# A change to a kernel

A Trainium2 kernel in raw Bass. Each change is traced through the code before it is run; then its result is given, and at the end why.

## The inputs

From the reference program:

~~~python
D_MODEL = 1024
BATCH = 1
SEQ = 256
DEPTH = 2
HEAD_DIM = 64
Q_BLOCK = 128
A_HEADS = 4
A_QK = A_HEADS * 2 * HEAD_DIM
A_V = A_HEADS * 2 * HEAD_DIM
B_HEADS = 8
B_W = B_HEADS * HEAD_DIM
GRID_W = 64
NA_ROWS_MAX = 8
NA_COLS = 16
C_HEADS = 8
C_W = C_HEADS * HEAD_DIM
C_CONFIGS = ((128, 1), (512, 4), (2048, 16))
T5_BUCKETS = 32
T5_MAX_DIST = 1024
T5_HEADS = A_HEADS + C_HEADS
D_FF = 2816
N_BRANCH = 3
IN_SPLITS = [A_QK, A_QK, A_V, B_W, B_W, B_W, C_W, C_W, C_W]
IN_COLS = sum(IN_SPLITS) + N_BRANCH * D_MODEL
EPS = 1e-6
kernel_name = "hybrid_gated_diff_na_dilated_encoder"
_drawn_inputs = setup_inputs
def setup_inputs(seed: int = 0) -> dict:
    key = jax.random.key(seed)
    ks = jax.random.split(key, 26)
    nrm = lambda k, shape, s: jax.random.normal(k, shape, jnp.float32) * s
    gain = lambda k, shape: 1.0 + 0.05 * jax.random.normal(k, shape, jnp.float32)
    D = D_MODEL
    return {
        "x": nrm(ks[0], (BATCH, SEQ, D), 1.0),
        "g_ff1": gain(ks[1], (DEPTH, D)),
        "w1_ff1": nrm(ks[2], (DEPTH, D, D_FF), D ** -0.5),
        "w3_ff1": nrm(ks[3], (DEPTH, D, D_FF), D ** -0.5),
        "w2_ff1": nrm(ks[4], (DEPTH, D_FF, D), D_FF ** -0.5),
        "g_mix": gain(ks[5], (DEPTH, D)),
        "w_in": nrm(ks[6], (DEPTH, D, IN_COLS), D ** -0.5),
        "lam_q1": nrm(ks[7], (DEPTH, HEAD_DIM), 0.1),
        "lam_k1": nrm(ks[8], (DEPTH, HEAD_DIM), 0.1),
        "lam_q2": nrm(ks[9], (DEPTH, HEAD_DIM), 0.1),
        "lam_k2": nrm(ks[10], (DEPTH, HEAD_DIM), 0.1),
        "subln_g": gain(ks[11], (DEPTH, 2 * HEAD_DIM)),
        "na_rpb": nrm(ks[12], (DEPTH, B_HEADS, 2 * NA_ROWS_MAX - 1, 2 * NA_COLS - 1), 0.5),
        "t5_table": nrm(ks[13], (T5_BUCKETS, T5_HEADS), 0.5),
        "w_br_a": nrm(ks[14], (DEPTH, A_V, D), A_V ** -0.5),
        "w_br_b": nrm(ks[15], (DEPTH, B_W, D), B_W ** -0.5),
        "w_br_c": nrm(ks[16], (DEPTH, C_W, D), C_W ** -0.5),
        "w_o": nrm(ks[17], (DEPTH, D, D), D ** -0.5),
        "g_ff2": gain(ks[18], (DEPTH, D)),
        "w1_ff2": nrm(ks[19], (DEPTH, D, D_FF), D ** -0.5),
        "w3_ff2": nrm(ks[20], (DEPTH, D, D_FF), D ** -0.5),
        "w2_ff2": nrm(ks[21], (DEPTH, D_FF, D), D_FF ** -0.5),
        "g_final": gain(ks[22], (D,)),
    }
def setup_inputs(seed=0):
    import zlib
    import numpy as np
    out = dict(_drawn_inputs(seed))
    spreads = {}
    factors = {'lam_q2': 5.341}
    for name, (base, spread) in spreads.items():
        noise = np.random.default_rng([zlib.crc32(name.encode()), seed]).standard_normal(out[name].shape)
        drawn = base * np.exp(spread * noise) if base else spread * noise
        out[name] = __import__('jax').numpy.asarray(drawn.astype(out[name].dtype))
    for name, factor in factors.items():
        out[name] = (out[name] * factor).astype(out[name].dtype)
    return out
~~~

## The kernel

This version passes the check below. Parts that the changes do not touch are left out, as marked.

~~~python
from contextlib import ExitStack
import math
import concourse.bass as bass
from concourse import mybir
F32 = mybir.dt.float32
F32R = mybir.dt.float32r
ALU = mybir.AluOpType
ACT = mybir.ActivationFunctionType
P = 128
D = 1024
S = 256
DEPTH = 2
DFF = 2816
TILES = S // P
KC = D // P
FC = 256
CHUNKS = DFF // FC
DH = 64
HEADS_W = 512
BLK = HEADS_W // P
A_HEADS, B_HEADS, C_HEADS = 4, 8, 8
GRID_W, NA_COLS, NA_ROWS = 64, 16, 8
EPS = 1e-6
BIG = 1e30
BC, BB, BA = 0, 1, 2
UCOLS = 2048
SLOTS = 3
# ... lines 28 to 41 left out
PAIRS = 12
OT_AT = {4: [(BC, 0)], 6: [(BC, 1)], 9: [(BB, 0)], 10: [(BB, 1)], 14: [(BA, 0), (BA, 1)]}
G_FF1, G_MIX, G_FF2, G_NEXT, SUBLN, NEGLAM, NPAR = 0, 8, 16, 24, 32, 33, 34
T5_HEADS = A_HEADS + C_HEADS
GRID_H = S // GRID_W
assert (UNITS - U_WO - 1) % SLOTS == 0 and U_MIX % SLOTS == 0
RPB_ROWS, RPB_PITCH = TILES * GRID_H, 128
MASK_AT = [6 + 3 * j for j in range(DEPTH * BLK + 1)]
# ... lines 50 to 62 left out
def map_columns(ap, other=False):
    return bass.AP(ap.tensor, ap.offset + (DH if other else 0), [list(ap.ap[0]), [S - DH if other else S + DH, 2], [P, TILES], [1, DH]])
def bcast(ap, n):
    return bass.AP(ap.tensor, ap.offset, [list(ap.ap[0]), list(ap.ap[-1]), [0, n]])
def build(nc, x_in, stream, params_in, lam_in, g_final, t5_table, rpb, c_ident, c_mask, c_onehot, c_lncount, out):
    with ExitStack() as ctx:
        def sb(name, shape, dt=F32):
            return ctx.enter_context(nc.sbuf_tensor(name, shape, dt))
# ... lines 71 to 73 left out
        whi = sb("whi", [P, SLOTS, UCOLS], F32R)
        wlo = sb("wlo", [P, SLOTS, UCOLS], F32R)
        x = sb("x", [P, TILES, D])
        xT = sb("xT", [P, KC, 2, S], F32R)
        xTh, xTl = xT[:, :, 0, :], xT[:, :, 1, :]
        nat = sb("nat", [P, 4, 512])
        silu = sb("silu", [P, TILES, FC])
        pTa = silu
        h = sb("h", [P, TILES, FC])
        h_flat, silu_flat = (part[:, :, :].rearrange("p a b -> p (a b)") for part in (h, silu))
        rms_row, rms_diag = h[:, 0, :], h[:, 1, :]
        ones = silu[:, 0, 0:P]
        hTh = sb("hTh", [P, 2, S], F32R)
        hTl = sb("hTl", [P, 2, S], F32R)
        vh, vl = hTh, hTl
        hTh_last = sb("hTh_last", [P, 2, S], F32R)
        hTl_last = sb("hTl_last", [P, 2, S], F32R)
        qkT = sb("qkT", [P, 3, 2, BLK, S])
        pairh, pairl = hTh_last, hTl_last
        merged = qkT[:, BC, :, :, :].rearrange("p a b s -> p a (b s)")
        v = sb("v", [P, 3, TILES, HEADS_W])
        gate = sb("gate", [P, 2, TILES, D])
        bias = sb("bias", [P, 2, 2, TILES, S])
        sneg = sb("sneg", [P, 2, TILES, S])
        probs = sb("probs", [P, 2, TILES, S])
        pTh = sb("pTh", [P, 2, TILES, S], F32R)
        pTl = sb("pTl", [P, 2, TILES, S], F32R)
        o = sb("o", [P, TILES, HEADS_W])
        ff_row, ff_diag, ff_ones = o[:, 0, 0:S], o[:, 0, S:2 * S], o[:, 1, 0:P]
        oTh = sb("oTh", [P, BLK, S], F32R)
        oTl = sb("oTl", [P, BLK, S], F32R)
# ... lines 105 to 111 stand in the diff
        sumsq = sb("sumsq", [P, TILES])
        meansq = sb("meansq", [P, TILES])
        rstd = sb("rstd", [P, 3, TILES])
        negmax = sb("negmax", [P, 2, TILES])
        den = sb("den", [P, 2, TILES])
        warm_in = sneg[:, 0, 0, :].bitcast(mybir.dt.bfloat16)
# ... lines 118 to 130 left out
        bank = [ctx.enter_context(nc.psum_tensor(f"bank{i}", [P, 512], F32)) for i in range(8)]
        t5_rows = nc.dram_tensor("t5_rows", [T5_HEADS, 512], F32, kind="Internal").ap()
        masked = nc.dram_tensor("masked", [DEPTH * BLK, P, 2 * TILES * S], F32, kind="Internal").ap()
# ... lines 134 to 137 left out
        tail_done, tail_x, tail_square, tail_mean, tail_rstd, x_times_g, out0_ready, out1_early, out1_late = map(
            sem, ("tail_done", "tail_x", "tail_square", "tail_mean", "tail_rstd", "x_times_g", "out0_ready", "out1_early", "out1_late"))
        ident_landed, params_landed, const_landed, mask_landed, lam_landed, t5_stored, gfin_landed, out_stored = map(
            sem, ("ident_landed", "params_landed", "const_landed", "mask_landed", "lam_landed", "t5_stored", "gfin_landed", "out_stored"))
        bias_landed = [sem(f"bias_landed{i}") for i in range(2)]
        masked_stored = sem("masked_stored")
        half_done, unit_used, quarter_turned, h_turned, scores_ready, probs_turned, pv_done, o_turned, t5_product, y_done, row_product = map(
            sem, ("half_done", "unit_used", "quarter_turned", "h_turned", "scores_ready", "probs_turned",
# ... lines 146 to 155 left out
        ff_diag_ready, ff_row_product, ff_row_ready, ff_ones_set, half_copied, summed, a_scaled = map(
            sem, ("ff_diag_ready", "ff_row_product", "ff_row_ready", "ff_ones_set", "half_copied", "summed", "a_scaled"))
# ... lines 158 to 177 left out
        def n_summed(l, f, c, blk):
            return c * BLK + ((2 * l + f) * (CHUNKS - 1) * BLK - BLK + blk + 1)
# ... lines 180 to 185 left out
        def n_bias(l, s):
            per = {BC: 2, BB: 1, BA: 1}
            return 16 * DEPTH * BLK + l * (16 * sum(per[q // 4] for q in range(s % 2, PAIRS, 2))) + 16 * sum(per[q // 4] for q in range(s % 2, s + 1, 2))
# ... lines 189 to 195 left out
        def product_banks(j):
            first = 2 if j > PAIRS + 2 and j % 2 else 0
# ... lines 198 to 200 left out
        def _(sp):
# ... lines 202 to 206 left out
            def load_unmasked(j):
                l, blk, ring = j // BLK, j % BLK, j % 2
# ... lines 209 to 219 left out
            def load_bias(l, s):
                b, blk, ring = s // 4, s % 4, s % 2
                if b == BB:
                    sp.dma_start(bias[:, ring, :, :, :].rearrange("p m t k -> p (m t k)"), masked[l * BLK + blk, :, :]).then_inc(bias_landed[ring], 16)
# ... lines 224 to 228 left out
            def load_piece(u, k):
                cols = slice(k * 512, (k + 1) * 512)
                landed = raw_landed[slot_of(u)] if k == 3 else piece_landed[3 * u + k]
                sp.dma_start(raw[:, slot_of(u), cols], stream[u, :, cols]).then_inc(landed, 16)
# ... lines 233 to 245 left out
            for l in range(DEPTH):
                for u in range(3 if l == 0 else 1, U_MIX - 2):
                    load(l, u)
                    if l == 0 and u in MASK_AT:
# ... lines 250 to 252 left out
                        if j < DEPTH * BLK:
                            load_unmasked(j)
                sp.wait_ge(t5_stored, 16)
                sp.wait_ge(masked_stored, 16 * DEPTH * BLK)
# ... lines 257 to 269 left out
            sp.dma_start(out[0, P:S, 512:D], nat[:, 3, :]).then_inc(out_stored, 16)
            sp.wait_ge(out_stored, 48)
        @block.gpsimd
        def _(pool):
# ... lines 274 to 279 left out
            def inverse_rms(l, j):
                pool.wait_ge(meansq_ready, n_norm(l, j))
                pool.tensor_tensor(rstd[:, 0, :], meansq[:, :], minus_half[:, 0:TILES], ALU.pow).then_inc(pool_pow, 1)
                pool.wait_ge(pool_pow, n_norm(l, j))
                one = rstd[:, 0, :]
                both = bass.AP(one.tensor, one.offset, [list(one.ap[0]), [0, 2], [1, TILES]])
                pool.tensor_tensor(rstd[:, 1:3, :], both, factors[:, :, :], ALU.mult).then_inc(rstd_ready, 1)
# ... lines 287 to 292 left out
            pool.tensor_tensor(products, pairs[:, :, 0, :], pairs[:, :, 1, :], ALU.mult).then_inc(lam_step, 1)
            width, step = DH, 1
            while width > 1:
                width //= 2
                pool.wait_ge(lam_step, step)
                dst = products[:, :, 0:width] if width > 1 else lam_dot[:, :].rearrange("p (a d) -> p a d", d=1)
                pool.tensor_tensor(dst, products[:, :, 0:width], products[:, :, width:2 * width], ALU.add).then_inc(lam_step, 1)
# ... lines 300 to 303 left out
            for l in range(DEPTH):
                pool.wait_ge(lam_step, step)
                neglam = params[:, l, NEGLAM:NEGLAM + 1]
# ... lines 307 to 309 left out
                pool.tensor_scalar(neglam, neglam, -lam_init(l), None, ALU.add).then_inc(setup_done, 1)
                subln = params[:, l, SUBLN:SUBLN + 1]
                pool.tensor_scalar(subln, subln, 1.0 - lam_init(l), None, ALU.mult).then_inc(setup_done, 1)
            for l in range(DEPTH):
                if l:
                    inverse_rms(l, 0)
                if l == 0:
                    pool.wait_ge(mask_landed, 16)
                    for j in range(DEPTH * BLK):
                        pool.wait_ge(bias_landed[j % 2], 32 * (j // 2 + 1))
                        tiles = bias[:, j % 2, :, :, :].rearrange("p m t k -> p (m t) k")
                        every = bass.AP(mask[:, :].tensor, mask[:, :].offset, [list(mask[:, :].ap[0]), [0, 2 * TILES], [1, S]])
                        pool.tensor_tensor(tiles, tiles, every, ALU.add).then_inc(bias_masked, 1)
# ... lines 323 to 326 left out
                pool.wait_ge(a_mean, l + 1)
                pool.tensor_tensor(a_rstd[:, :], a_meansq[:, :], minus_half[:, :], ALU.pow).then_inc(a_rstd_ready, 1)
                inverse_rms(l, 2)
                pool.memset(ff_ones, 1.0).then_inc(ff_ones_set, 1)
            for t in range(TILES):
                pool.wait_ge(tail_mean, t + 1)
# ... lines 333 to 340 stand in the diff
                if l * UNITS + u >= DEPTH * UNITS:
                    return
                s = slot_of(u)
                act.wait_ge(unit_used, n_unit(l, before_in_slot(u), i) + CREDIT)
                act.wait_ge(raw_landed[s], n_landed(l, u, i))
                act.activation(whi[:, s, :], raw[:, s, :], ACT.Copy).then_inc(hi_ready, 1)
            def piece_to_hi(u, k):
                s, cols = slot_of(u), slice(k * 512, (k + 1) * 512)
                act.wait_ge(raw_landed[s] if k == 3 else piece_landed[3 * u + k], 16)
                act.activation(whi[:, s, cols], raw[:, s, cols], ACT.Copy).then_inc(hi_ready if k == 3 else piece_hi, 1)
            def quarter(l, inst, q):
                t, n = q % 2, q // 2
                dst = xTh[:, 4 * n:4 * n + 4, t * P:(t + 1) * P]
# ... lines 354 to 359 left out
                act.activation(dst, src.rearrange("p (a b) -> p a b", a=4), ACT.Copy).then_inc(quarter_hi, 1)
            def squares(l, inst):
                for t in range(TILES):
# ... lines 363 to 366 left out
                    act.activation((probs, sneg)[t][:, :, :, :].rearrange("p a b c -> p (a b c)"), x[:, t, :], ACT.Square,
                                   accum_out=sumsq[:, t:t + 1]).then_inc(squared, 1)
# ... lines 369 to 371 left out
            def h_to_hi(l, f, c, down_done=None):
# ... lines 373 to 375 left out
                act.activation((hTh_last if down_done is None else hTh)[:, :, :], h[:, :, :], ACT.Copy).then_inc(h_hi, 1)
            def first_silu(l, f, u):
                for t in range(TILES):
                    if t == 0:
                        act.wait_ge(half_done, n_unit(l, u))
                    else:
                        act.wait_ge(unit_used, n_unit(l, u) + CREDIT)
                    act.activation(silu[:, t, :], bank[t][:, 0:FC], ACT.Silu, scale=rstd[:, 0, t:t + 1]).then_inc(silu_done, 1)
            def copy_halves(l, f, c, u, i):
                for blk in range(BLK):
                    if blk == 0:
                        act.wait_ge(half_done, n_unit(l, u, i))
                    if blk == 2:
                        act.wait_ge(unit_used, n_unit(l, u, i) + CREDIT)
                        act.wait_ge(h_split, n_chunk(l, f, c - 1))
                    part = slice(blk % 2 * S, (blk % 2 + 1) * S)
                    act.activation((h_flat if blk >= 2 else silu_flat)[:, part], bank[4 + blk][:, S:2 * S], ACT.Copy).then_inc(half_copied, 1)
# ... lines 393 to 401 left out
            def later_quarters(l, inst, u):
# ... lines 403 to 412 left out
                else:
# ... lines 414 to 416 left out
                    to_hi(l, u)
            def ffn(l, f, u0, j, following):
                to_hi(l, u0 + 3)
                act.wait_ge(rstd_ready, n_norm(l, j))
                act.activation(warm[:, :], factors[:, 0, :], ACT.Silu)
                first_silu(l, f, u0 + 1)
                to_hi(l, u0 + 4)
                def chunk(c, u, i, first=False, last=False):
                    if first:
                        first_h_to_hi(l, f)
                    else:
                        h_to_hi(l, f, c - 1, down_done=n_unit(l, u - 1, i))
# ... lines 429 to 437 stand in the diff
                    chunk(i + 2, u0 + 5, i)
                chunk(CHUNKS - 1, u0 + 3 * CHUNKS - 4, 0, last=True)
                if l < DEPTH - 1 or following != NEXT:
                    quarter(l, following, 0)
                    quarter(l, following, 1)
            def pair_to_hi(l, s):
# ... lines 444 to 453 left out
            for l in range(DEPTH):
# ... lines 455 to 458 left out
                def branch(b):
                    for p in range(3):
                        u = U_QKV + 2 * p
                        to_hi(l, u + 3, b * 2)
                        if p == 0:
                            for t in range(TILES):
                                if t == 0:
                                    act.wait_ge(half_done, n_unit(l, u + 1, b * 2))
                                else:
                                    act.wait_ge(unit_used, n_unit(l, u + 1, b * 2) + CREDIT)
                                act.activation(v[:, b, t, :], bank[t][:, :], ACT.Copy, scale=rstd[:, 0, t:t + 1]).then_inc(v_out, 1)
                        to_hi(l, u + 4, b * 2)
# ... lines 471 to 477 left out
                for j in range(len(MIX) + 4):
                    u = U_MIX + j
                    kind, b, n, a = MIX[j] if j < len(MIX) else ("wo", 0, 0, 0)
                    if kind == "gate" and a == 1:
                        for t in range(TILES):
                            if t == 0:
                                act.wait_ge(half_done, n_unit(l, u))
                            else:
                                act.wait_ge(unit_used, n_unit(l, u) + CREDIT)
                            act.activation(gate[:, b % 2, t, n * 512:(n + 1) * 512], bank[t][:, :], ACT.Tanh,
                                           scale=rstd[:, 1, t:t + 1]).then_inc(gate_ready, 1)
# ... lines 489 to 493 left out
                    for w in due[:1]:
                        to_hi(l, w)
# ... lines 496 to 504 left out
                    if j < PAIRS:
                        if j >= 1:
                            act.wait_ge(probs_turned, n_probs_turned(l, j - 1, 0 if j - 1 >= 8 else 1))
                        for m in range(2):
                            act.wait_ge(biased, l * 24 + 2 * j + m + 1)
                            for t in range(TILES):
                                e = act.activation(probs[:, m, t, ::-1], sneg[:, m, t, :], ACT.Exp, scale=-1.0,
                                                   bias=negmax[:, m, t:t + 1], accum_out=den[:, m, t:t + 1])
                            e.then_inc(exp_done, 1)
                    for b2, half in OT_AT.get(j, []):
# ... lines 515 to 519 left out
                            act.wait_ge(unit_used, n_unit(l, U_MIX + 9) + CREDIT)
                        dst, src = o_parts(b2, half)[0], o_turns(b2, half)
                        act.activation(dst, src, ACT.Copy, **({"scale": params[:, l, SUBLN:SUBLN + 1]} if b2 == BA else {})).then_inc(o_hi, 1)
                    for w in due[1:]:
                        to_hi(l, w)
                later_quarters(l, 3, U_FFN2 + 2)
# ... lines 526 to 535 stand in the diff
            act.wait_ge(x_times_g, 3)
            act.wait_ge(tail_rstd, 2)
            act.activation(nat[:, 2, :], gate[:, 1, 1, 0:512], ACT.Copy, scale=tail_scale[:, 1:2]).then_inc(out1_early, 1)
            act.wait_ge(out1_early, 1)
            act.dma_start(out[0, P:S, 0:512], nat[:, 2, :]).then_inc(out_stored, 16)
        @block.tensor
        def _(pe):
            def three(dst, sh, sl, mh, ml, start, stop):
                pe.matmul(dst, sh, mh, start=start, stop=False)
                pe.matmul(dst, sh, ml, start=False, stop=False)
                return pe.matmul(dst, sl, mh, start=False, stop=stop)
            def opening_unit(u, k0, dst, start, stop, order, turn_at=None, turn=None):
                s, q0 = slot_of(u), k0 // 2
                split_waited, piece_waited = set(), set()
                for at, (k, t) in enumerate(order):
                    if at == turn_at:
                        turn()
                    cols, w = slice(t * P, (t + 1) * P), slice(k * 512, (k + 1) * 512)
                    sh, sl, mh, ml = xTh[:, k0 + k, cols], xTl[:, k0 + k, cols], whi[:, s, w], wlo[:, s, w]
                    if t not in split_waited:
                        pe.wait_ge(quarter_hi, n_quarter(0, 0, q0 + t))
                    if k not in piece_waited:
                        if k < 3:
                            pe.wait_ge(piece_hi, 3 * u + k + 1)
# ... lines 560 to 574 stand in the diff
                        last.then_inc(half_done if t == 0 else unit_used, 1)
            def unit_rows(l, u, i, th, tl, k0, dst, start, stop, before=(None, None), mid=None, pieces=False):
                s = slot_of(u)
                if not pieces:
                    pe.wait_ge(unit_split, n_unit(l, u, i) + CREDIT)
                for t in range(TILES):
# ... lines 581 to 584 left out
                    for k in range(4):
# ... lines 586 to 590 left out
                        cols, w = slice(t * P, (t + 1) * P), slice(k * 512, (k + 1) * 512)
                        last = three(dst[t], th[:, k0 + k, cols], tl[:, k0 + k, cols], whi[:, s, w], wlo[:, s, w],
                                     start and k == 0, stop and k == 3)
                    last.then_inc(half_done if t == 0 else unit_used, 1)
# ... lines 595 to 614 left out
                    turn_quarter(l, inst, 3)
                return go
            def ffn(l, f, u0, inst, following):
                ab = [bank[0][:, :], bank[1][:, :]]
                opening = l == f == 0
                def up_columns(c, u, i, a, first=False):
# ... lines 621 to 645 stand in the diff
                    for t in range(TILES):
                        for j in range(2):
                            last = pe.transpose(bank[2][:, j * S + t * P:j * S + (t + 1) * P], h[:, t, j * P:(j + 1) * P], ident[:, :])
                    last.then_inc(h_turned, 1)
                def row_of_rstd():
                    pe.wait_ge(ff_ones_set, l + f + 1)
                    pe.wait_ge(ff_diag_ready, 2 * l + f + 1)
                    for t in range(TILES):
                        w = slice(t * P, (t + 1) * P)
                        last = pe.matmul(bank[3][:, w], ff_ones, ff_diag[:, w], start=True, stop=True)
                    last.then_inc(ff_row_product, 1)
                def down_to_tail(c, u):
                    s = slot_of(u)
                    pe.wait_ge(unit_split, n_unit(l, u) + CREDIT)
# ... lines 660 to 670 stand in the diff
                    th, tl = (hTh_last, hTl_last) if last_chunk else (hTh, hTl)
                    pe.wait_ge(unit_split, n_unit(l, u, i) + CREDIT)
                    pe.wait_ge(h_split, n_chunk(l, f, c))
                    for n in range(2):
                        for t in range(TILES):
                            for j in range(2):
                                cols, w = slice(t * P, (t + 1) * P), slice(j * D + n * 512, j * D + (n + 1) * 512)
                                last = three(bank[2 * n + t][:, :], th[:, j, cols], tl[:, j, cols], whi[:, s, w], wlo[:, s, w],
                                             start and j == 0, stop and j == 1)
                                if last_chunk and (n, t, j) == (1, 0, 0):
                                    turn_quarter(l, following, 1)
                            if last_chunk and t == 0:
                                last.then_inc(y_done, 1)
                        last.then_inc(half_done if n == 0 else unit_used, 1)
# ... lines 685 to 691 stand in the diff
                    unit_rows(l, u0, 0, xTh, xTl, 0, ab, True, False, before=(split(l, inst, 0), split(l, inst, 1)), mid=later_quarters(l, inst))
                    unit_rows(l, u0 + 1, 0, xTh, xTl, 4, ab, False, True, before=(split(l, inst, 2), split(l, inst, 3)))
                up_columns(1, u0 + 2, 0, 0, first=True)
                turn_first_h()
                row_of_rstd()
                if opening:
                    pe.wait_ge(const_landed, 48)
                    pe.matmul(bank[1][0:T5_HEADS, :], t5_sb[:, :], v[0:32, 0, 0, :], start=True, stop=True).then_inc(t5_product, 1)
                up_columns(1, u0 + 3, 0, 1, first=True)
# ... lines 701 to 703 left out
                down(0, u0 + 4, 0, True, False)
# ... lines 705 to 708 left out
                with pe.Fori(0, CHUNKS - 3) as i:
                    chunk(i + 2, u0 + 5, i)
                chunk(CHUNKS - 1, u0 + 3 * CHUNKS - 4, 0)
                if l == DEPTH - 1 and f == 1:
                    down_to_tail(CHUNKS - 1, u0 + 3 * CHUNKS - 1)
                else:
                    down(CHUNKS - 1, u0 + 3 * CHUNKS - 1, 0, False, True)
# ... lines 716 to 722 left out
            for l in range(DEPTH):
                ffn(l, 0, U_FFN1, 0, 1)
                u = U_QKV
                def unit_columns(u, i, k0, p, start, stop):
                    s = slot_of(u)
                    pe.wait_ge(unit_split, n_unit(l, u, i) + CREDIT)
                    for blk in range(BLK):
                        dst = bank[2 * p + blk // 2][:, blk % 2 * S:(blk % 2 + 1) * S]
                        for k in range(4):
                            w = slice(k * 512 + blk * P, k * 512 + (blk + 1) * P)
                            last = three(dst, whi[:, s, w], wlo[:, s, w], xTh[:, k0 + k, :], xTl[:, k0 + k, :],
                                         start and k == 0 and blk % 2 == 0, stop and k == 3 and blk % 2 == 1)
                        if blk == 1:
                            last.then_inc(half_done, 1)
                    last.then_inc(unit_used, 1)
                def branch(b, first=False):
                    dst = [bank[0][:, :], bank[1][:, :]]
                    if first:
                        unit_rows(l, u, 0, xTh, xTl, 0, dst, True, False, before=(split(l, 1, 0), split(l, 1, 1)), mid=later_quarters(l, 1))
                        unit_rows(l, u + 1, 0, xTh, xTl, 4, dst, False, True, before=(split(l, 1, 2), split(l, 1, 3)))
                        pe.wait_ge(ones_set, l + 1)
                        pe.wait_ge(diag_ready, l + 1)
                        for t in range(TILES):
                            w = slice(t * P, (t + 1) * P)
                            last = pe.matmul(bank[6][:, w], ones, rms_diag[:, w], start=True, stop=True)
                        last.then_inc(row_product, 1)
                    else:
                        pe.wait_ge(v_out, l * 6 + b * 2)
                        unit_rows(l, u, b * 2, xTh, xTl, 0, dst, True, False)
                        unit_rows(l, u + 1, b * 2, xTh, xTl, 4, dst, False, True)
                    for p in (1, 2):
                        if not first:
# ... lines 755 to 757 left out
                branch(0, first=True)
                for b in (1, 2):
                    branch(b)
                def scores(s):
# ... lines 762 to 765 left out
                    for t in range(TILES):
                        for m in range(2):
                            if s and t == 0:
                                pe.wait_ge(biased, l * 24 + 2 * (s - 1) + m + 1)
                            rows = slice(DH * m, DH * m + DH)
                            dst = bank[2 + m][:, t * S:(t + 1) * S]
                            cols = slice(t * P, (t + 1) * P)
# ... lines 773 to 792 left out
                def values(s):
                    b, blk = s // 4, s % 4
# ... lines 795 to 804 left out
                    else:
                        pe.wait_ge(pT_split, l * 16 + 2 * s + 2)
                        pe.wait_ge(v_split, l * 8 + s + 1)
                        if b == BB and blk % 2 == 0:
                            pe.wait_ge(o_split, l * 6 + blk // 2 + 1)
# ... lines 810 to 817 left out
                def turn_o(half):
# ... lines 819 to 821 left out
                    for k in range(2):
                        blk = 2 * half + k
# ... lines 824 to 870 left out
        def _(dve):
# ... lines 872 to 874 left out
            dve.wait_ge(params_landed, 16)
            def piece_to_lo(u, k):
                s, cols = slot_of(u), slice(k * 512, (k + 1) * 512)
# ... lines 878 to 883 left out
            def to_lo(l, u, i=0):
# ... lines 885 to 888 left out
                dve.tensor_tensor(wlo[:, s, :], raw[:, s, :], whi[:, s, :].bitcast(F32), ALU.subtract).then_inc(unit_split, 1)
            def scale_quarter(l, inst, q):
                g = {0: G_FF1, 1: G_MIX, 3: G_FF2, NEXT: G_NEXT}[inst] + 4 * (q // 2)
                dve.wait_ge(quarter_turned, n_quarter(l, inst, q))
                dve.tensor_tensor(nat[:, q, :].rearrange("p (a b) -> p a b", a=4),
                                  bank[6 + q % 2][:, :].rearrange("p (a b) -> p a b", a=4),
                                  bcast(params[:, l % DEPTH, g:g + 4], P), ALU.mult).then_inc(quarter_scaled, 1)
            def split_quarter(l, inst, q):
                t, n = q % 2, q // 2
                src = bank[6 + q % 2][:, :] if inst == 2 else nat[:, q, :]
                cols = (slice(None), slice(4 * n, 4 * n + 4), slice(t * P, (t + 1) * P))
# ... lines 900 to 907 left out
            def mean_squares(l, j):
                dve.wait_ge(squared, n_norm(l, j) * 2)
                dve.tensor_scalar(meansq[:, :], sumsq[:, :], 1.0 / D, EPS, ALU.mult, ALU.add).then_inc(meansq_ready, 1)
            def residual(q, after_ffn=False):
                t, n = q % 2, q // 2
                w = slice(n * 512, (n + 1) * 512)
                dve.scalar_tensor_tensor(out=x[:, t, w], in0=bank[q][:, :], scalar=rstd[:, 1, t:t + 1] if after_ffn else 0.5, in1=x[:, t, w], op0=ALU.mult,
                                         op1=ALU.add).then_inc(quarter_ready, 1)
# ... lines 916 to 923 left out
            def first_h(l, f, j):
# ... lines 925 to 928 left out
                for t in range(TILES):
                    dve.wait_ge(silu_done, n_first(l, f, t))
                    dve.tensor_tensor(h[:, t, :], bank[t][:, FC:2 * FC], silu[:, t, :], ALU.mult).then_inc(gated, 1)
            def sum_halves(l, f, c):
                for blk in range(BLK):
                    dve.wait_ge(half_copied, n_summed(l, f, c, blk))
                    part = slice(blk % 2 * S, (blk % 2 + 1) * S)
                    sums = (h_flat if blk >= 2 else silu_flat)[:, part]
                    dve.tensor_tensor(sums, bank[4 + blk][:, 0:S], sums, ALU.add).then_inc(summed, 1)
                dve.wait_ge(summed, n_summed(l, f, c, 1))
                row = bass.AP(ff_row.tensor, ff_row.offset, [list(ff_row.ap[0]), [0, 2], list(ff_row.ap[-1])])
                dve.tensor_tensor(silu[:, :, :], silu[:, :, :], row, ALU.mult).then_inc(a_scaled, 1)
            def gate_later(l, f, c):
                dve.wait_ge(silu_done, n_later(l, f, c))
                dve.wait_ge(summed, n_summed(l, f, c, 3))
                dve.tensor_tensor(h_flat, h_flat, silu_flat, ALU.mult).then_inc(gated, 1)
# ... lines 945 to 962 left out
            def ffn(l, f, u0, j, following):
# ... lines 964 to 966 left out
                def chunk(c, u, i, first=False, last=False):
                    if first:
                        first_h_to_lo(l, f)
                        dve.wait_ge(ff_row_product, 2 * l + f + 1)
                        dve.tensor_copy(ff_row, bank[3][:, 0:S]).then_inc(ff_row_ready, 1)
# ... lines 972 to 974 left out
                    if first and l == f == 0:
                        dve.wait_ge(t5_product, 1)
                        dve.tensor_tensor(v[0:T5_HEADS, 1, 0, :], bank[1][0:T5_HEADS, :], v[0:T5_HEADS, 0, 1, :], ALU.add).then_inc(t5_biased, 1)
# ... lines 978 to 996 left out
                dve.wait_ge(half_done, n_unit(l, u))
# ... lines 998 to 1013 left out
            for l in range(DEPTH):
# ... lines 1015 to 1022 left out
                def evacuate_qk(b, c):
# ... lines 1024 to 1026 left out
                    for m in range(2):
                        if m == 0:
                            dve.wait_ge(half_done, n_unit(l, u, b * 2))
# ... lines 1030 to 1032 left out
                        dve.scalar_tensor_tensor(out=qkT[:, b, c, 2 * m:2 * m + 2, :], in0=src if c == 0 else src[:, :, ::-1],
                                                 scalar=DH ** -0.5 if c == 0 else 1.0, in1=row, op0=ALU.mult,
                                                 op1=ALU.mult).then_inc(qk_ready, 1)
# ... lines 1036 to 1039 left out
                def branch(b, first=False):
                    for p in range(3):
                        u = U_QKV + 2 * p
                        to_lo(l, u + 3, b * 2)
                        if first and p == 0:
                            dve.wait_ge(row_product, l + 1)
                            dve.tensor_copy(rms_row, bank[6][:, 0:S]).then_inc(row_ready, 1)
# ... lines 1047 to 1054 left out
                def add_branch(b, n, u):
# ... lines 1056 to 1058 left out
                    for t in range(TILES):
                        if t == 0:
                            dve.wait_ge(half_done, n_unit(l, u))
# ... lines 1062 to 1064 left out
                        dve.scalar_tensor_tensor(out=merged[:, t, w] if b == BC else nat[:, 2 * n + t, :],
                                                 in0=gate[:, b % 2, t, w], scalar=1.0, in1=product_banks(u - U_MIX)[t], op0=ALU.add,
                                                 op1=ALU.mult).then_inc(branch_read, 1)
# ... lines 1068 to 1071 left out
                    for t in range(TILES):
                        dve.wait_ge(branch_read, n_branch(l, b, n, t))
                        add = dve.tensor_tensor(merged[:, t, w], merged[:, t, w], nat[:, 2 * n + t, :], ALU.add)
                        add.then_inc(quarter_ready if b == BA else branch_added, 1)
# ... lines 1076 to 1088 left out
                def split_o(j):
                    for b2, half in OT_AT.get(j, []):
                        hi, lo = o_parts(b2, half)
                        dve.wait_ge(o_hi, l * 6 + 2 * b2 + half + 1)
                        dve.scalar_tensor_tensor(out=lo, in0=o_turns(b2, half), scalar=params[:, l, SUBLN:SUBLN + 1] if b2 == BA else 1.0,
                                                 in1=hi.bitcast(F32), op0=ALU.mult, op1=ALU.subtract).then_inc(o_split, 1)
                def read_values(s):
# ... lines 1096 to 1099 left out
                    for t in range(TILES):
                        r = dve.tensor_tensor_reduce(out=junk[:, t, :], in0=o[:, t, w], in1=o[:, t, w], scale=1.0, scalar=0.0,
                                                     op0=ALU.mult, op1=ALU.add, accum_out=a_sumsq[:, t, s - 4 * BA:s - 4 * BA + 1])
# ... lines 1103 to 1111 left out
                for j in range(len(MIX) + 4):
                    u = U_MIX + j
                    kind, b, n, a = MIX[j] if j < len(MIX) else ("wo", 0, 0, 0)
                    if j == PAIRS + 2:
                        dve.wait_ge(a_rstd_ready, l + 1)
                        oa = o[:, :, :].rearrange("p t (a b) -> p (t a) b", b=P)
                        dve.tensor_tensor(oa, oa, bcast(a_rstd[:, :], P), ALU.mult).then_inc(a_normed, 1)
# ... lines 1119 to 1126 left out
                    if j == PAIRS + 1:
                        dve.wait_ge(a_squared, l * 4 + 4)
                        dve.tensor_scalar(a_meansq[:, :], a_sumsq[:, :, :].rearrange("p a b -> p (a b)"), 1.0 / P, EPS, ALU.mult,
                                          ALU.add).then_inc(a_mean, 1)
# ... lines 1131 to 1143 left out
                    if j < PAIRS:
# ... lines 1145 to 1147 left out
                        if j < 8:
                            dve.wait_ge(rden_ready, l * 12 + j + 1)
                            for m in range(2):
                                for t in range(TILES):
                                    w = dve.tensor_scalar(probs[:, m, t, :], probs[:, m, t, :], r[:, m, t:t + 1], None, ALU.mult)
                                w.then_inc(normed, 1)
                        else:
                            dve.wait_ge(rden_ready, l * 12 + j + 1)
                            dve.tensor_scalar(lrden[:, :], r[:, 1, :], params[:, l, NEGLAM:NPAR], None, ALU.mult)
                            for t in range(TILES):
                                w = dve.tensor_scalar(probs[:, 0, t, :], probs[:, 0, t, :], r[:, 0, t:t + 1], None, ALU.mult)
                            w.then_inc(a_premix, 1)
                            dve.wait_ge(a_premix, l * 4 + (j - 8) + 1)
                            for t in range(TILES):
                                w = dve.scalar_tensor_tensor(out=probs[:, 0, t, :], in0=probs[:, 1, t, :], scalar=lrden[:, t:t + 1],
                                                             in1=probs[:, 0, t, :], op0=ALU.mult, op1=ALU.add)
# ... lines 1164 to 1167 left out
                    if j == len(MIX) + 1:
                        dve.wait_ge(half_done, n_unit(l, u))
# ... lines 1170 to 1172 left out
                    if j == len(MIX) + 3:
                        dve.wait_ge(half_done, n_unit(l, u))
                        residual(2)
                        scale_quarter(l, 3, 1)
                        split_quarter(l, 3, 1)
                        dve.wait_ge(unit_used, n_unit(l, u) + CREDIT)
# ... lines 1179 to 1208 stand in the diff
def shape_constants():
    import numpy as np
    delta = 255 - np.arange(511)
    n = np.abs(delta)
    large = 8 + (np.log(np.maximum(n, 1).astype(np.float32) / 8) / math.log(1024 / 8) * 8).astype(np.int32)
    bucket = np.where(delta > 0, 16, 0) + np.where(n < 8, n, np.minimum(large, 15))
# ... lines 1215 to 1221 left out
    key_col = (GRID_W - 1 - np.arange(S) % GRID_W)[None]
    mask = np.where((key_col >= start) & (key_col < start + NA_COLS), 0, -BIG).astype(np.float32)
    return np.eye(P, dtype=np.float32), mask, onehot, lncount
def weight_stream(w):
# ... lines 1226 to 1228 left out
    for l in range(DEPTH):
# ... lines 1230 to 1232 left out
        def ffn(u, w1, w3, w2):
            def up(c, a):
                cols = slice(c * FC, (c + 1) * FC)
                return rows(np.concatenate([w1[:, cols], w3[:, cols]], 1), a)
            def down(c):
                return w2[c * FC:(c + 1) * FC].reshape(2, P, D).transpose(1, 0, 2).reshape(P, UCOLS)
# ... lines 1239 to 1241 left out
            for k, m in enumerate(units + [down(CHUNKS - 1)]):
# ... lines 1243 to 1246 left out
        first = {BA: 0, BB: 3 * HEADS_W, BC: 6 * HEADS_W}
        for b in (BC, BB, BA):
            for c in (2, 0, 1):
                for a in range(2):
                    c0 = first[b] + c * HEADS_W
                    stream[u] = rows(w_in[:, c0:c0 + HEADS_W], a)
                    u += 1
        which = {BA: 0, BB: 1, BC: 2}
        for kind, b, n, a in MIX:
            if kind == "gate":
                c0 = 9 * HEADS_W + which[b] * D + n * 512
                stream[u] = rows(w_in[:, c0:c0 + 512], a)
# ... lines 1259 to 1266 left out
def kernel(**inputs):
# ... lines 1268 to 1274 left out
    params = np.concatenate([gains, w["subln_g"][:, None]], 1).transpose(2, 0, 1)
    lam = np.stack([w["lam_q1"], w["lam_k1"], w["lam_q2"], w["lam_k2"]], 1)
    rpb = np.zeros((DEPTH, 2, B_HEADS, TILES, GRID_H, RPB_PITCH), np.float32)
    for half in range(2):
        for t in range(TILES):
            first = GRID_H - 1 - (2 * t + half) + NA_ROWS - 1
            rpb[:, half, :, t, :, 48:48 + 2 * NA_COLS - 1] = w["na_rpb"][:, :, first:first - GRID_H:-1, ::-1]
    eye, mask, onehot, lncount = shape_constants()
    arrays = {"x": w["x"], "stream": weight_stream(w), "params": params, "lam": lam, "g_final": w["g_final"],
# ... lines 1284 to 1294 left out
~~~

## The check

Each version is built for the chip and then run in the instruction-level simulator with its race detector on. The run must end, and the outputs must be finite and agree with the reference within bounds. A version can fail by a data race, a semaphore race, a deadlock, NaN or inf, wrong values, a read of memory that it has not written, or a refusal by the build. The simulator fills memory that was never written with NaN and refuses most reads of bytes that still belong to an earlier tile.

## Change 1, to the kernel above

~~~diff
--- before.py
+++ after.py
@@ -105,7 +105,7 @@
         ident = sb("ident", [P, P])
         mask = sb("mask", [P, S])
         params = sb("params", [P, DEPTH, NPAR])
-        tail_sums = sb("tail_sums", [P, 4])
+        tail_sums = sb("tail_sums", [P, 5])
         tail_means = sb("tail_means", [P, TILES])
         tail_scale = sb("tail_scale", [P, TILES])
         t5_sb = sb("t5_sb", [32, T5_HEADS])
@@ -333,8 +333,8 @@
                 pool.tensor_tensor(tail_scale[:, t:t + 1], tail_means[:, t:t + 1], minus_half[:, 0:1], ALU.pow).then_inc(tail_rstd, 1)
         @block.scalar
         def _(act):
+            act.dma_start(params[:, :, 0:NEGLAM], params_in).then_inc(params_landed, 16)
             act.dma_start(raw[:, slot_of(0), 0:512], stream[0, :, 0:512]).then_inc(piece_landed[0], 16)
-            act.dma_start(params[:, :, 0:NEGLAM], params_in).then_inc(params_landed, 16)
             act.wait_ge(half_set, 3)
             act.activation(warm[:, :], factors[:, 0, :], ACT.Silu)
             def to_hi(l, u, i=0):
@@ -429,9 +429,9 @@
                     to_hi(l, u + 3, i)
                     copy_halves(l, f, c, u + 1, i)
                     later_silu(l, f, c)
-                    to_hi(l, u + 4, i)
                     if last:
                         h_to_hi(l, f, c)
+                    to_hi(l, u + 4, i)
                     to_hi(l, u + 5, i)
                 chunk(1, u0 + 2, 0, first=True)
                 with act.Fori(0, CHUNKS - 3) as i:
@@ -526,10 +526,10 @@
                 if l == DEPTH - 1:
                     act.dma_start(gate[:, 0, 0, :], bass.AP(g_final.tensor, 0, [[0, P], [1, D]])).then_inc(gfin_landed, 16)
                 ffn(l, 1, U_FFN2, 2, NEXT)
-            for k, (t, n) in enumerate([(0, 0), (0, 1), (1, 0)]):
+            for k, (t, c0, width) in enumerate([(0, 0, 512), (0, 512, 512), (1, 0, 512), (1, 512, 256)]):
                 act.wait_ge(tail_x, k + 1)
-                act.activation((probs[:, 0], probs[:, 1], sneg[:, 0])[k].rearrange("p a b -> p (a b)"), x[:, t, n * 512:(n + 1) * 512], ACT.Square,
-                               scale=D ** -0.5, accum_out=tail_sums[:, k:k + 1]).then_inc(tail_square, 1)
+                act.activation((probs[:, 0], probs[:, 1], sneg[:, 0], sneg[:, 1])[k].rearrange("p a b -> p (a b)")[:, 0:width],
+                               x[:, t, c0:c0 + width], ACT.Square, scale=D ** -0.5, accum_out=tail_sums[:, k:k + 1]).then_inc(tail_square, 1)
             act.wait_ge(x_times_g, 2)
             act.wait_ge(tail_rstd, 1)
             act.activation(nat[:, 0:2, :].rearrange("p a b -> p (a b)"), gate[:, 1, 0, :], ACT.Copy, scale=tail_scale[:, 0:1]).then_inc(out0_ready, 1)
@@ -560,15 +560,17 @@
                         else:
                             pe.wait_ge(hi_ready, n_unit(0, u))
                     pe.matmul(dst[t], sh, mh, start=start and k == 0, stop=False)
+                    if t in split_waited:
+                        pe.matmul(dst[t], sl, mh, start=False, stop=False)
                     if k not in piece_waited:
                         if k < 3:
                             pe.wait_ge(piece_split, 3 * u + k + 1)
                         else:
                             pe.wait_ge(unit_split, n_unit(0, u) + CREDIT)
-                    pe.matmul(dst[t], sh, ml, start=False, stop=False)
+                    last = pe.matmul(dst[t], sh, ml, start=False, stop=stop and k == 3)
                     if t not in split_waited:
                         pe.wait_ge(quarter_split, n_quarter(0, 0, q0 + t))
-                    last = pe.matmul(dst[t], sl, mh, start=False, stop=stop and k == 3)
+                        last = pe.matmul(dst[t], sl, mh, start=False, stop=stop and k == 3)
                     split_waited.add(t)
                     piece_waited.add(k)
                     if k == 3:
@@ -621,25 +623,49 @@
                     s, by_piece = slot_of(u), opening and first and a == 0
                     if not by_piece:
                         pe.wait_ge(unit_split, n_unit(l, u, i) + CREDIT)
-                    steps = [(k, blk) for k in range(4) for blk in range(BLK)]
-                    for k, blk in steps:
-                        if by_piece and blk == 0:
+                    def with_high(k, blk, start, stop):
+                        w = slice(k * 512 + blk * P, k * 512 + (blk + 1) * P)
+                        return pe.matmul(bank[4 + blk][:, :], whi[:, s, w], xT[:, 4 * a + k, :, :].rearrange("p a s -> p (a s)"), start=start, stop=stop)
+                    def with_low(k, blk, stop):
+                        w = slice(k * 512 + blk * P, k * 512 + (blk + 1) * P)
+                        return pe.matmul(bank[4 + blk][:, 0:S], wlo[:, s, w], xT[:, 4 * a + k, 0, :], start=False, stop=stop)
+                    if by_piece:
+                        for k in range(4):
                             if k < 3:
                                 pe.wait_ge(piece_split, 3 * u + k + 1)
                             else:
                                 pe.wait_ge(unit_split, n_unit(l, u) + CREDIT)
-                        if a == 0 and k == 0 and not first:
-                            pe.wait_ge(summed, n_summed(l, f, c - 1, blk))
-                        w = slice(k * 512 + blk * P, k * 512 + (blk + 1) * P)
-                        both = xT[:, 4 * a + k, :, :].rearrange("p a s -> p (a s)")
-                        ends = a == 1 and k == 3
-                        if not ends:
-                            pe.matmul(bank[4 + blk][:, :], whi[:, s, w], both, start=a == 0 and k == 0, stop=False)
-                        last = pe.matmul(bank[4 + blk][:, 0:S], wlo[:, s, w], xT[:, 4 * a + k, 0, :], start=False, stop=False)
-                        if ends:
-                            last = pe.matmul(bank[4 + blk][:, :], whi[:, s, w], both, start=False, stop=True)
-                        if (k, blk) == (3, 1):
-                            last.then_inc(half_done, 1)
+                            for blk in range(BLK):
+                                with_high(k, blk, k == 0, False)
+                            for blk in range(BLK):
+                                last = with_low(k, blk, False)
+                                if (k, blk) == (3, 1):
+                                    last.then_inc(half_done, 1)
+                    elif a == 0:
+                        for blk in range(BLK):
+                            if not first:
+                                pe.wait_ge(summed, n_summed(l, f, c - 1, blk))
+                            for k in range(4):
+                                with_high(k, blk, k == 0, False)
+                        for blk in range(BLK):
+                            for k in range(4):
+                                last = with_low(k, blk, False)
+                            if blk == 1:
+                                last.then_inc(half_done, 1)
+                    else:
+                        for blk in range(BLK):
+                            if blk % 2:
+                                for k in range(4):
+                                    with_low(k, blk, False)
+                                for k in range(4):
+                                    last = with_high(k, blk, False, k == 3)
+                            else:
+                                for k in range(4):
+                                    with_high(k, blk, False, False)
+                                for k in range(4):
+                                    last = with_low(k, blk, k == 3)
+                            if blk == 1:
+                                last.then_inc(half_done, 1)
                     last.then_inc(unit_used, 1)
                 def turn_first_h():
                     pe.wait_ge(gated, n_first(l, f, 1))
@@ -660,11 +686,13 @@
                     pe.wait_ge(h_split, n_chunk(l, f, c))
                     for t in range(TILES):
                         for n in range(2):
-                            for j in range(2):
-                                cols, w = slice(t * P, (t + 1) * P), slice(j * D + n * 512, j * D + (n + 1) * 512)
-                                last = three(bank[2 * n + t][:, :], hTh_last[:, j, cols], hTl_last[:, j, cols], whi[:, s, w], wlo[:, s, w],
-                                             False, j == 1)
-                            last.then_inc(tail_done, 1)
+                            width = 256 if t == n == 1 else 512
+                            for c0 in range(0, 512, width):
+                                for j in range(2):
+                                    cols, w = slice(t * P, (t + 1) * P), slice(j * D + n * 512 + c0, j * D + n * 512 + c0 + width)
+                                    last = three(bank[2 * n + t][:, c0:c0 + width], hTh_last[:, j, cols], hTl_last[:, j, cols], whi[:, s, w],
+                                                 wlo[:, s, w], False, j == 1 and c0 + width == 512)
+                                last.then_inc(tail_done, 1)
                 def down(c, u, i, start, stop):
                     last_chunk = stop
                     s = slot_of(u)
@@ -685,7 +713,7 @@
                         if last_chunk and n == 0:
                             turn_quarter(l, following, 0)
                 if opening:
-                    opening_unit(u0, 0, ab, True, False, [(0, 0), (0, 1), (1, 0), (1, 1), (2, 0), (2, 1), (3, 0), (3, 1)],
+                    opening_unit(u0, 0, ab, True, False, [(0, 0), (1, 0), (0, 1), (1, 1), (2, 0), (2, 1), (3, 0), (3, 1)],
                                  turn_at=4, turn=later_quarters(l, inst))
                     opening_unit(u0 + 1, 4, ab, False, True, [(0, 0), (0, 1), (1, 0), (1, 1), (2, 0), (3, 0), (2, 1), (3, 1)])
                 else:
@@ -1179,30 +1207,33 @@
                         residual(3)
                 later_quarters(l, 3, 2, U_FFN2 + 2)
                 ffn(l, 1, U_FFN2, 2, NEXT)
-            def tail_residual(k, t, n):
-                w = slice(n * 512, (n + 1) * 512)
+            def tail_residual(k, t, c0, width):
+                w = slice(c0, c0 + width)
                 dve.wait_ge(tail_done, k)
-                dve.scalar_tensor_tensor(out=x[:, t, w], in0=bank[2 * n + t][:, :], scalar=rstd[:, 1, t:t + 1], in1=x[:, t, w], op0=ALU.mult,
-                                         op1=ALU.add).then_inc(tail_x, 1)
+                dve.scalar_tensor_tensor(out=x[:, t, w], in0=bank[2 * (c0 // 512) + t][:, c0 % 512:c0 % 512 + width], scalar=rstd[:, 1, t:t + 1],
+                                         in1=x[:, t, w], op0=ALU.mult, op1=ALU.add).then_inc(tail_x, 1)
                 dve.wait_ge(tail_x, k)
             def times_g(t, n):
                 w = slice(n * 512, (n + 1) * 512)
                 dve.tensor_tensor(gate[:, 1, t, w], x[:, t, w], gate[:, 0, 0, w], ALU.mult).then_inc(x_times_g, 1)
             dve.wait_ge(gfin_landed, 16)
-            tail_residual(1, 0, 0)
+            tail_residual(1, 0, 0, 512)
             times_g(0, 0)
-            tail_residual(2, 0, 1)
+            tail_residual(2, 0, 512, 512)
             times_g(0, 1)
-            tail_residual(3, 1, 0)
+            tail_residual(3, 1, 0, 512)
             dve.wait_ge(tail_square, 2)
             dve.scalar_tensor_tensor(out=tail_means[:, 0:1], in0=tail_sums[:, 0:1], scalar=EPS, in1=tail_sums[:, 1:2], op0=ALU.add,
                                      op1=ALU.add).then_inc(tail_mean, 1)
             times_g(1, 0)
-            tail_residual(4, 1, 1)
-            dve.tensor_tensor_reduce(out=silu[:, :, :].rearrange("p a b -> p (a b)"), in0=x[:, 1, 512:D], in1=x[:, 1, 512:D],
-                                     scale=1.0 / D, scalar=EPS, op0=ALU.mult, op1=ALU.add, accum_out=tail_sums[:, 3:4]).then_inc(tail_square, 1)
+            tail_residual(4, 1, 512, 256)
+            tail_residual(5, 1, 768, 256)
             dve.wait_ge(tail_square, 4)
-            dve.tensor_tensor(tail_means[:, 1:2], tail_sums[:, 2:3], tail_sums[:, 3:4], ALU.add).then_inc(tail_mean, 1)
+            dve.scalar_tensor_tensor(out=tail_sums[:, 4:5], in0=tail_sums[:, 2:3], scalar=EPS, in1=tail_sums[:, 3:4], op0=ALU.add,
+                                     op1=ALU.add).then_inc(tail_square, 1)
+            dve.wait_ge(tail_square, 5)
+            dve.tensor_tensor_reduce(out=silu[:, 0, :], in0=x[:, 1, 768:D], in1=x[:, 1, 768:D], scale=1.0 / D, scalar=tail_sums[:, 4:5],
+                                     op0=ALU.mult, op1=ALU.add, accum_out=tail_means[:, 1:2]).then_inc(tail_mean, 1)
             dve.wait_ge(tail_rstd, 2)
             dve.scalar_tensor_tensor(out=nat[:, 3, :], in0=x[:, 1, 512:D], scalar=tail_scale[:, 1:2], in1=gate[:, 0, 0, 512:D],
                                      op0=ALU.mult, op1=ALU.mult).then_inc(out1_late, 1)
~~~

### Trace

1. Hunks in order.
- H1: `tail_sums` grows from [P,4] to [P,5].
- H2: the two opening ACT DMAs swap (`params_landed`, `piece_landed[0]`).
- H3: in ACT's last chunk, `h_to_hi(l, f, c)` moves ahead of `to_hi(l, u + 4, i)` (`h_hi`, `hi_ready`, `hTh_last`).
- H4: ACT tail squares go from 3 to 4 (`tail_x`, `tail_square`, `sneg[:, 1]`, `tail_sums[:, 3]`).
- H5: `opening_unit` reorders sl·mh and sh·ml (banks 0-1, `piece_split`, `quarter_split`, `stop`).
- H6: `up_columns` is reordered (banks 4-7, `summed`, `half_done`, `unit_used`, start/stop).
- H7: `down_to_tail` splits bank 3 into two 256-column halves; `tail_done` counts to 5.
- H8: the opening order of unit u0 changes (`piece_hi`, `piece_split`).
- H9: the DVE tail has five residuals and new sums (`tail_x`, `tail_square`, `tail_mean`, `silu[:, 0, :]`, bank 3).

2. H1 and H2. H1 adds 4 bytes per partition. In H2 each DMA keeps its own semaphore, and readers wait for the full 16 (`dve.wait_ge(params_landed, 16)`; `piece_landed[3 * u + k], 16`). No reader relies on issue order.

3. H3. Last chunk: c = 10, u = u0 + 29. The final down unit is u0 + 32 = u + 3, so u + 4 = u0 + 33 belongs to the next stage.
Can `h_to_hi` now wait on something that needs `to_hi(u + 4)`? Its own waits (lines 373-375) are left out. Its input `h` comes from `gate_later`, which waits on `silu_done` and `summed`; ACT issued `copy_halves` and `later_silu` before this point in both versions. Unit u + 4 is consumed after down(10), which itself waits for `h_split`. No cycle forms from the printed lines, and the `hi_ready` increments keep their order.

4. H5 with H8. Order for u0: (0,0), (1,0), (0,1), (1,1), then the turn at `at == 4`.
- (0,0): waits `quarter_hi`, `piece_hi ≥ 3u+1`; sh·mh with start; waits `piece_split ≥ 3u+1`; sh·ml; waits `quarter_split`; sl·mh.
- (1,0): t=0 is in `split_waited`; waits `piece_hi ≥ 3u+2`; sh·mh, sl·mh; waits `piece_split ≥ 3u+2`; sh·ml.
- (0,1): waits the quarter q0+1; sh·mh with start in bank 1; piece 0 is already waited; waits `quarter_split`; sl·mh.
- (3,1): sl·mh early, `last` is sh·ml with the stop.

Does the early sl·mh read `xTl` unsplit? It runs only once t has passed `pe.wait_ge(quarter_split, ...)`, and that quarter covers `4 * n:4 * n + 4`, all four k. Each step issues exactly three products. At k = 3 both t are in `split_waited`, so stop is set once per bank.
Is there a cycle from waiting on piece 1 before quarter 1? Lines 233-245 and the ACT/DVE opening order are left out. PE produces nothing inside `opening_unit` before the turn at `at == 4`, and the old order also passed both the piece-1 and quarter-1 waits before that turn. The set of waits ahead of the first PE output is the same.

5. H6, accumulation.
- by_piece (a=0): per k, four `with_high` (start at k=0, one per bank), then four `with_low` into columns 0:256, after the `piece_split` wait.
- a=0 otherwise: per blk, wait `summed` for c−1 (if not `first`), then start on k=0 over the whole bank. All lows follow. Where it is made, the `summed` wait still precedes the first write of each bank.
- a=1, blk 0 and 2: four highs without stop, then lows with stop on k=3, covering only columns 0:256. blk 1 and 3: lows first, then highs with stop over 512 columns.

Is a stop on half the bank wrong? The Trainium skill, "PSUM — Partial Sum Buffer", states that the last-matmul flag acts like no flag and that only the first-matmul flag clears written-bits. No start occurs in a=1, so all writes accumulate. Each bank gets 8 highs, 8 lows, one start and one stop.

6. H6, signals. One `half_done` and one `unit_used` per call, as before. In a=1, `half_done` rides on blk 1's last high, after all writes to banks 4 and 5. `copy_halves` reads banks 4-5 after `half_done`, and banks 6-7 after `unit_used`. Meanwhile PE writes banks 6-7 only. The Trainium skill, "TensorE: Matmul & The Clock Gate", states that matmuls end in program order, so one increment on the last covers the earlier ones. The halves stay in separate banks.

7. H7, run by hand.
- t=0, n=0: bank 0, `tail_done` = 1.
- t=0, n=1: bank 2, = 2.
- t=1, n=0: bank 1, = 3.
- t=1, n=1, c0=0: bank 3 columns 0:256, weights j·1024+512..768, stop False, = 4.
- c0=256: bank 3 columns 256:512, six matmuls, stop at j=1, = 5.

There is no wait between c0=0 and c0=256. With start False both halves add onto the sums from down(0..9), so the values are right.

8. H9 against H7. `tail_residual(4, 1, 512, 256)` waits `dve.wait_ge(tail_done, k)` with k=4, then reads `bank[2 * (512 // 512) + 1][:, 0:256]`, which is bank 3.
What does PE do after increment 4? It issues the six matmuls into `bank[3][:, 256:512]` at once. Is the DVE read ordered against them? `tail_done ≥ 4` covers only the c0=0 matmuls. PE does not wait on `tail_x`. DVE waits for 5 only in the next call, after the read. The other DVE waits before it (`tail_square ≥ 2`, `tail_x ≥ 3`) derive from `tail_done ≤ 3`.
Both accesses span all 128 partitions, so every quadrant is shared. The bytes are disjoint, but the PSUM page cited in step 5 states that a TensorE write and a VectorE read of one bank and quadrant collide even at disjoint columns, and that guards go by bank and quadrant, not by address. In the old code each `tail_done` released a bank that PE had finished. Here a DVE read and PE writes of bank 3 have no order between them.

9. H4 and the rest of H9.
- ACT k=3 waits `tail_x ≥ 4`, reads x[:,1,512:768], writes 256 columns of `sneg[:, 1]` and `tail_sums[:, 3]`. Residual 5 writes x[:,1,768:1024], which is disjoint.
- `tail_square`: ACT gives 1-4; DVE's increment comes after its wait for 4, so 5 has one source.
- `tail_sums[:, 4:5]` is written by DVE and read after `tail_square ≥ 5`. It holds sums 2 + EPS + 3; the reduce adds the last 256 squares over D. `silu[:, 0, :]` is [P,256], matching the inputs.
- A pointer as `scalar` of `tensor_tensor_reduce` is new; whether the builder accepts it, the Trainium skill does not say.
- `tail_mean` still counts 2. The final write to `nat[:, 3, :]` follows `tail_x ≥ 5`.

10. Weighing. Counts, accumulation flags and arithmetic close in steps 2-6 and 9. The fault shown by printed lines is step 8: the read of bank 3 columns 0:256 has no order against the matmuls into columns 256:512 on any schedule, though whether they overlap in time depends on how early DVE arrives. A refusal of the pointer seed would come earlier but has no printed support. The forecast is a PSUM bank conflict in the tail, reported as a data race; a pass would need the detector to track bytes only.

Verdict before the run: it fails with a data race (chance of passing: 36 in 100).

### Result

The version failed with a data race.

~~~text
PsumBankConflict: PSUM bank conflict (core 0): DVE READ(bank3) and the earlier PE WRITE(bank3) both use PSUM bank 3, partitions 0-31, and nothing orders them: the earlier instruction is PE instruction #7164 and engine DVE is only synchronized with PE instructions through #7158.
Prior Instruction I-7302 :  PE Matmult out=[dt.float32@bank3_set+256:[[512, 128], [1, 256]]] in=[dt.float32r@whi_set+5888:[[6144, 128], [1, 256]], dt.float32r@hTl_last_set+384:[[512, 128], [1, 128]]] start_tensor_calc=False stop_tensor_calc=True tile_size=(128, 128) tile_position=(0, 0)  update:S[tail_done]++1
Current Instruction I-8917 : DVE TensorScalarPtr wait:S[tail_done]>=4 out=[dt.float32@x_set+1536:[[2048, 128], [1, 256]]] in=[dt.float32@bank3_set:[[512, 128], [1, 256]], dt.float32@rstd_set+3:[[6, 128], [1, 1]], dt.float32@x_set+1536:[[2048, 128], [1, 256]]] op0=AluOpType.mult reverse0=False op1=AluOpType.add reverse1=False apply_transpose=False is_tensor_scalar_addr=False is_scalar_tensor_tensor=True is_tensor_tensor_scan=False negate_second_output=False  update:S[tail_x]++1
~~~

## Trying a fix

Step 8 names it: I-8917 is `tail_residual(4, 1, 512, 256)` behind `tail_done` 4, and I-7302, the fifth increment, writes bank 3 from column 256. The first bank 3 read must wait for 5.

~~~diff
--- before.py
+++ after.py
@@ -1210,5 +1210,5 @@
             def tail_residual(k, t, c0, width):
                 w = slice(c0, c0 + width)
-                dve.wait_ge(tail_done, k)
+                dve.wait_ge(tail_done, k if k < 4 else 5)
                 dve.scalar_tensor_tensor(out=x[:, t, w], in0=bank[2 * (c0 // 512) + t][:, c0 % 512:c0 % 512 + width], scalar=rstd[:, 1, t:t + 1],
                                          in1=x[:, t, w], op0=ALU.mult, op1=ALU.add).then_inc(tail_x, 1)
~~~

Both bank 3 reads now follow the last increment of `tail_done`, and PE writes no bank after it. Calls 1 to 3 read banks 0, 2 and 1, each finished by then. PE waits for nothing in the DVE tail, so no cycle arises, and all counts stay. The residual risk lies behind the old stop: the new sums, mainly the pointer `tail_sums[:, 4:5]` as seed of `tensor_tensor_reduce`. A pass is likely. Chance of passing: 87 in 100.

The patched version passed the check.

The run confirms that ordering the first read of bank 3 behind the fifth increment cures the fault; the patched version was not run on a chip. It gives up overlapping that read with the matmuls of the second group, so the increment after the `c0 = 0` group releases no reader of its own. "PE writes no bank after it" leans on lines 716 to 722 and 824 to 870, which are left out.

## Why change 1 failed

The deciding rule is in the Trainium skill, "PSUM — Partial Sum Buffer": two engines must be ordered per bank and quadrant, even at disjoint columns.

A chip would be harmed when the accesses overlap in time: that page reports a collision error, status 1004, and mostly wrong read data (not run for this kernel).

The trace in hindsight. Step 8 decided it, with the real cause; the six matmuls counted in step 7 hold.

Step 4 lists (3,1) of unit u0 as ending "with the stop". That call passes `stop` as False, so the stop falls only in unit u0 + 1; one stop per bank still holds.

Step 5 has a false claim: "only the first-matmul flag clears written-bits". The cited page says a 1- or 2-byte PE transpose clears them whatever its flag. `up_columns` contains no transpose, so the finding of that step stands.

Steps 3 and 4 rested on left-out lines and said so; "No reader relies on issue order" in step 2 did too, without saying so.

The doubt in step 9 is settled: the builder accepts the pointer `scalar`. The patched version keeps it, along with the stop on half a bank and the reorderings; they passed together in the simulator, which proves none of them alone, nor on a chip.

To carry over. When a semaphore increment releases a PSUM bank to another engine, as after each column piece here, check whether TensorE still writes the same bank and quadrant after it with no order against that engine's access. The rule holds for any two of TensorE, VectorE and ScalarE, for reads and writes alike, and disjoint columns do not lift it.
